# A change to a kernel

A Trainium2 kernel in Tile. Each change is traced through the code before it is run; then its result is given, and at the end why.

## The inputs

From the reference program:

~~~python
D_MODEL = 1024
BATCH = 1
SEQ = 512
DEPTH = 2
N_MIXERS = 2
N_RET = (DEPTH + 1) // 2
N_FOX = DEPTH // 2
D_PLE = 256
D_FF = 2816
EPS = 1e-6
RET_DK = 256
RET_HEADS = D_MODEL // RET_DK
RET_DV = 2 * RET_DK
RET_CHUNK = 128
ROPE_BASE = 10000.0
RET_IN = RET_HEADS * (2 * RET_DK + 2 * RET_DV)
FOX_DH = 64
FOX_HEADS = D_MODEL // FOX_DH
FOX_BLOCK = 128
FOX_IN = 3 * FOX_HEADS * FOX_DH + FOX_HEADS
kernel_name = "hybrid_retention_forgetting_attention_macaron"
_drawn_inputs = setup_inputs
def setup_inputs(seed: int = 0) -> dict:
    key = jax.random.key(seed)
    ks = jax.random.split(key, 14)
    f32 = jnp.float32
    nrm = lambda k, shape, fan: jax.random.normal(k, shape, f32) * (fan ** -0.5)
    return {
        "x": jax.random.normal(ks[0], (BATCH, SEQ, D_MODEL), f32),
        "p": jax.random.normal(ks[1], (DEPTH, BATCH, SEQ, D_PLE), f32),
        "norm_w": 1.0 + 0.02 * jax.random.normal(ks[2], (DEPTH, 4, D_MODEL), f32),
        "ffn_w_in": nrm(ks[3], (DEPTH, 2, D_MODEL, 2 * D_FF), D_MODEL),
        "ffn_w_out": nrm(ks[4], (DEPTH, 2, D_FF, D_MODEL), D_FF),
        "ret_w_in": nrm(ks[5], (N_RET, D_MODEL, RET_IN), D_MODEL),
        "ret_gn_w": 1.0 + 0.02 * jax.random.normal(ks[6], (N_RET, RET_HEADS, RET_DV), f32),
        "ret_w_out": nrm(ks[7], (N_RET, RET_HEADS * RET_DV, D_MODEL), RET_HEADS * RET_DV),
        "fox_w_in": nrm(ks[8], (N_FOX, D_MODEL, FOX_IN), D_MODEL),
        "fox_b_f": jax.random.uniform(ks[9], (N_FOX, FOX_HEADS), f32, 1.0, 4.0),
        "fox_w_out": nrm(ks[10], (N_FOX, D_MODEL, D_MODEL), D_MODEL),
        "ple_w_proj": nrm(ks[11], (DEPTH, D_PLE, D_MODEL), D_PLE),
        "ple_w_gate": nrm(ks[12], (DEPTH, D_MODEL, D_MODEL), D_MODEL),
        "final_norm_w": 1.0 + 0.02 * jax.random.normal(ks[13], (D_MODEL,), f32),
    }
def setup_inputs(seed=0):
    import zlib
    import numpy as np
    out = dict(_drawn_inputs(seed))
    spreads = {}
    factors = {}
    for name, (base, spread) in spreads.items():
        noise = np.random.default_rng([zlib.crc32(name.encode()), seed]).standard_normal(out[name].shape)
        drawn = base * np.exp(spread * noise) if base else spread * noise
        out[name] = __import__('jax').numpy.asarray(drawn.astype(out[name].dtype))
    for name, factor in factors.items():
        out[name] = (out[name] * factor).astype(out[name].dtype)
    return out
~~~

## The kernel

This version passes the check below. Parts that the changes do not touch are left out, as marked.

~~~python
import math
from contextlib import ExitStack
import numpy as np
import concourse.bass as bass
import concourse.tile as tile
from concourse import mybir
from concourse._compat import with_exitstack
from concourse.masks import make_identity
F32 = mybir.dt.float32
F32R = mybir.dt.float32r
AF = mybir.ActivationFunctionType
ALU = mybir.AluOpType
AX = mybir.AxisListType
P = 128
S = 512
D = 1024
KB = D // P
NT = S // P
DFF = 2816
NF = DFF // P
EPS = 1e-6
# ... lines 22 to 34 stand in the diff
            hi = self.split_pool.tile([P, 1024], F32R, name="whi")
# ... lines 36 to 45 stand in the diff
        self.used += 1
        return self.ready[self.used - 1]
@with_exitstack
def trunk(ctx, tc, a):
    nc = tc.nc
    ctx.enter_context(tc.manual_schedule(engines={mybir.EngineType.PE}))
    const = ctx.enter_context(tc.tile_pool(name="const", bufs=1))
    hpool = ctx.enter_context(tc.tile_pool(name="hpool", bufs=1))
    hnpool = ctx.enter_context(tc.tile_pool(name="hnpool", bufs=KB))
    wraw = ctx.enter_context(tc.tile_pool(name="wraw", bufs=3))
    wsplit = ctx.enter_context(tc.tile_pool(name="wsplit", bufs=LOOKAHEAD + 1))
    tmp = ctx.enter_context(tc.tile_pool(name="tmp", bufs=7))
    stat = ctx.enter_context(tc.tile_pool(name="stat", bufs=1))
    psum = ctx.enter_context(tc.tile_pool(name="psum", bufs=8, space=bass.MemoryType.PSUM))
    dram = ctx.enter_context(tc.tile_pool(name="dram", bufs=1, space=bass.MemoryType.DRAM))
    W = Weights(nc, wraw, wsplit)
    ffn_src = []
    for i in range(4):
        ins = [(a["ffn_w_in"][i, m], a["ffn_w_in"][i, NF + m]) for m in range(NF)]
        outs = [
            [a["ffn_w_out"][i, m][:, k0 * P : k1 * P] for k0, k1 in ((0, 8), (8, 16), (16, 22))]
            for m in range(KB)
        ]
        ffn_src.append((ins, outs))
    ret_qk = [[a["ret_qk"][c] for c in (2 * h, 2 * h + 1, 8 + 2 * h, 9 + 2 * h)] for h in range(RH)]
# ... lines 71 to 77 stand in the diff
    ple_p = [[a["ple_proj"][l, c] for c in range(2)] for l in range(2)]
    def plan_ffn(i):
        for g, u in ffn_src[i][0]:
            W.plan += [g, u]
        for cs in ffn_src[i][1]:
            W.plan += cs
    def plan_ple(l):
        for m in range(KB):
            if m % 4 == 0:
                W.plan.append(ple_p[l][m // 4])
            W.plan.append(ple_g[l][m])
# ... lines 89 to 135 stand in the diff
            nc.vector.tensor_tensor(out=lo, in0=src, in1=hi.bitcast(F32), op=ALU.subtract)
        else:
            nc.scalar.activation(hi, src, AF.Identity, scale=scale)
            nc.vector.scalar_tensor_tensor(
                out=lo, in0=src, scalar=scale, in1=hi.bitcast(F32), op0=ALU.mult, op1=ALU.subtract
            )
    def mm3(out, wh, wl, xh, xl, first, last):
# ... lines 143 to 171 stand in the diff
            for j in range(NT):
                nc.tensor.matmul(
                    total[:, 2 * j : 2 * j + 2], self.acc[:, j * P : (j + 1) * P], ones[:, 0:2],
                    start=True, stop=True,
                )
            self.c = stat.tile([P, NT], F32, name="cols")
            rsqrt(self.c, total[:, 0 : 2 * NT : 2], 1.0 / D, cols=True)
            return self.c
    def rsqrt(out, src, scale, cols=False):
        if cols:
            n = out.shape[1]
            v, t = (stat.tile([P, n], F32, name=x)[:, :] for x in ("cv", "ct"))
        else:
            v, t = temp(), temp()
        nc.vector.tensor_scalar(out=v, in0=src, scalar1=scale, scalar2=EPS, op0=ALU.mult, op1=ALU.add)
        nc.scalar.activation(t, v, AF.Sqrt)
        nc.vector.reciprocal(out, t)
        nc.vector.tensor_tensor(out=t, in0=out, in1=out, op=ALU.mult)
        nc.vector.tensor_tensor(out=t, in0=t, in1=v, op=ALU.mult)
        nc.vector.tensor_scalar(out=t, in0=t, scalar1=-0.5, scalar2=1.5, op0=ALU.mult, op1=ALU.add)
        nc.vector.tensor_tensor(out=out, in0=out, in1=t, op=ALU.mult)
    def proj(src, n):
        wh, wl = W.take(src)
        o = bank()
        for k in range(KB):
# ... lines 197 to 214 stand in the diff
                ahi.append(hi)
# ... lines 216 to 223 stand in the diff
                    finish(*held)
                held = (g, u)
            finish(*held)
            for m, cs in enumerate(outs):
                o = bank()
                k = 0
                for c in cs:
                    wh, wl = W.take(c)
                    for j in range(c.shape[1] // P):
# ... lines 233 to 242 stand in the diff
                o = bank()
# ... lines 244 to 250 stand in the diff
        os = [bank() for _ in range(NT)]
        for c in range(4):
            wh, wl = W.take(srcs[c])
            for j in range(2):
                k = 2 * c + j
                js = slice(j * S, (j + 1) * S)
                for t in range(NT):
                    ts_ = slice(t * P, (t + 1) * P)
# ... lines 259 to 263 left out
    def retention(n, nxt):
        with tc.tile_pool(name="ret", bufs=1, reuse_waits="tile") as pool:
            cs = pool.tile([P, S], F32, name="cos")
# ... lines 267 to 270 left out
            def rotate(x1, x2):
                out = []
                for s, (p, q, op) in enumerate(((cs, sn, ALU.subtract), (sn, cs, ALU.add))):
                    t1, t2 = temp(), temp()
                    nc.vector.tensor_tensor(out=t1, in0=x1, in1=p, op=ALU.mult)
                    nc.vector.tensor_tensor(out=t2, in0=x2, in1=q, op=ALU.mult)
                    nc.vector.tensor_tensor(out=t1, in0=t1, in1=t2, op=op)
                    hi = pool.tile([P, S], F32R, name="qkhi", bufs=4)
                    lo = pool.tile([P, S], F32R, name="qklo", bufs=4)
# ... lines 280 to 286 stand in the diff
                    nc.scalar.activation(sq, os[d], AF.Square)
                    if acc is None:
                        acc = sq
                    else:
# ... lines 291 to 298 stand in the diff
                rn = pool.tile([P, S], F32, name="rn")
                rsqrt(rn, r2, 1.0 / S)
                nc.vector.tensor_tensor(out=rn, in0=rn, in1=n.r, op=ALU.mult)
                return rn
            y = None
            for hd in range(RH):
                dk = pool.tile([P, S], F32, name="decay", bufs=2)
# ... lines 306 to 319 left out
                    hi = pool.tile([P, S], F32R, name="vhi", bufs=NT)
                    lo = pool.tile([P, S], F32R, name="vlo", bufs=NT)
# ... lines 322 to 324 left out
                for j in range(NT):
                    w = S - j * P
                    s = bank()
                    for b in range(2):
                        ks, qs = slice(j * P, (j + 1) * P), slice(j * P, S)
                        mm3(s[:, :w], kk[b][0][:, ks], kk[b][1][:, ks], q[b][0][:, qs], q[b][1][:, qs],
                            b == 0, b == 1)
                    t1 = temp()
                    nc.vector.scalar_tensor_tensor(
                        out=t1[:, :w], in0=s[:, :w], scalar=rk2[:, j : j + 1], in1=dk[:, :w],
                        op0=ALU.mult, op1=ALU.mult,
                    )
                    hi = pool.tile([P, w], F32R, name=f"uhi{j}")
# ... lines 338 to 379 stand in the diff
                    nc.vector.scalar_tensor_tensor(
                        out=t1, in0=os[d], scalar=gnw[:, 4 * hd + d : 4 * hd + d + 1], in1=rn,
# ... lines 382 to 541 stand in the diff
                t1 = temp()
                nc.sync.dma_start(out=t1, in_=pv[b])
                hi = pool.tile([P, S], F32R, name=f"phi{b}")
                lo = pool.tile([P, S], F32R, name=f"plo{b}")
# ... lines 546 to 577 stand in the diff
    ple(0, norms[3], norms[4])
# ... lines 579 to 593 stand in the diff
    ang = (np.arange(S, dtype=np.float32)[None, :] * inv[:, None]).astype(np.float32).astype(np.float64)
    rot = np.stack([np.cos(ang), np.sin(ang)]).astype(np.float32)
    lg = np.log1p(-np.exp2(-5.0 - np.arange(RH)))
    d = np.arange(S)[None, :] - np.arange(P)[:, None]
    decay = np.where(d[None] >= 0, np.exp(lg[:, None, None] * np.maximum(d, 0)[None]), 0.0) / 16.0
    return rot, decay.astype(np.float32)
def _layout(x, p, norm_w, ffn_w_in, ffn_w_out, ret_w_in, ret_gn_w, ret_w_out,
            fox_w_in, fox_b_f, fox_w_out, ple_w_proj, ple_w_gate, final_norm_w):
    c = np.ascontiguousarray
    def tiles(w):
# ... lines 604 to 611 left out
    small = np.concatenate(
# ... lines 613 to 618 left out
        axis=1,
    )
    wi, wo = ffn_w_in.reshape(4, D, 2 * DFF), ffn_w_out.reshape(4, DFF, D)
    rw, fx = ret_w_in[0], fox_w_in[0]
    rot, decay = _constants()
    return {
# ... lines 625 to 627 left out
        "rot": rot,
        "decay": decay,
        "ffn_w_in": np.stack([tiles(wi[i]) for i in range(4)]),
        "ffn_w_out": np.stack([tiles(wo[i]) for i in range(4)]),
        "ret_qk": c(tiles(rw[:, :2048])),
        "ret_v": c(wide(rw[:, 2048:4096])),
        "ret_g": c(tiles(rw[:, 4096:])),
# ... lines 635 to 641 stand in the diff
            [
                ple_w_proj[i].reshape(2, P, 2, 4, P).transpose(2, 1, 3, 0, 4).reshape(2, P, 1024)
                for i in range(2)
            ]
        ),
    }
def kernel(**inputs):
# ... lines 649 to 652 left out
    aps = {
        k: nc.dram_tensor(f"in_{k}", v.shape, mybir.dt.from_np(v.dtype), kind="ExternalInput").ap()
        for k, v in arrays.items()
    }
    aps["outT"] = nc.dram_tensor("outT", (D, S), F32, kind="ExternalOutput").ap()
# ... lines 658 to 661 left out
~~~

## The check

Each version is built for the chip and then run in the instruction-level simulator with its race detector on. The run must end, and the outputs must be finite and agree with the reference within bounds. A version can fail by a data race, a semaphore race, a deadlock, NaN or inf, wrong values, a read of memory that it has not written, or a refusal by the build. The simulator fills memory that was never written with NaN and refuses most reads of bytes that still belong to an earlier tile. Tile gives a tile its slot at its first write; tiles of one tag take their slots in the order in which the code first writes them, while other ready work may be reordered; a deadlock over slots is found when the kernel is built. The race detector takes semaphore waits and drains, with what follows from them, as order. Queue order serves between TensorE's matmuls and transposes, except in the row-tile case below; on another engine it does not order a compute instruction's write after an earlier compute instruction's read, whatever the distance. It also counts as data races, when nothing orders them, two engines on one PSUM bank and 32-partition quadrant, reads included; two matmuls from different row tiles of one tiling mode into one bank and quadrant; and two Pool instructions in which different Q7 cores both read or both write the same 16 partitions, the cores being counted from each operand's start partition. A wait on an engine's compute instruction covers its earlier compute instructions. Most reads of SBUF or PSUM bytes last written under another tensor's name are refused, padding included.

## Change 1, to the kernel above

~~~diff
--- before.py
+++ after.py
@@ -22,13 +22,16 @@
 RH = 4
 FH = 16
 LOOKAHEAD = 3
+KEPT = 6
 class Weights:
     def __init__(self, nc, raw_pool, split_pool):
         self.nc, self.raw_pool, self.split_pool = nc, raw_pool, split_pool
         self.plan, self.ready, self.used = [], [], 0
+        self.low = nc.vector
+        self.limit = None
     def emit(self, upto):
         nc = self.nc
-        while len(self.ready) < min(upto, len(self.plan)):
+        while len(self.ready) < min(upto, self.limit):
             src = self.plan[len(self.ready)]
             n = src.shape[1]
             raw = self.raw_pool.tile([P, 1024], F32, name="wraw")
@@ -36,10 +39,30 @@
             lo = self.split_pool.tile([P, 1024], F32R, name="wlo")
             nc.sync.dma_start(out=raw[:, :n], in_=src)
             nc.scalar.copy(hi[:, :n], raw[:, :n])
-            nc.vector.tensor_tensor(
+            self.low.tensor_tensor(
                 out=lo[:, :n], in0=raw[:, :n], in1=hi[:, :n].bitcast(F32), op=ALU.subtract
             )
             self.ready.append((hi, lo))
+    def emit_parts(self, count, width):
+        nc = self.nc
+        tiles = [
+            (
+                self.raw_pool.tile([P, 1024], F32, name="wraw"),
+                self.split_pool.tile([P, 1024], F32R, name="whi"),
+                self.split_pool.tile([P, 1024], F32R, name="wlo"),
+            )
+            for _ in range(count)
+        ]
+        for c in range(0, 1024, width):
+            cs = slice(c, c + width)
+            for src, (raw, hi, lo) in zip(self.plan, tiles):
+                nc.sync.dma_start(out=raw[:, cs], in_=src[:, cs])
+                nc.vector.tensor_copy(hi[:, cs], raw[:, cs])
+                nc.vector.tensor_tensor(
+                    out=lo[:, cs], in0=raw[:, cs], in1=hi[:, cs].bitcast(F32), op=ALU.subtract
+                )
+            yield
+        self.ready += [(hi, lo) for _, hi, lo in tiles]
     def take(self, src):
         assert self.plan[self.used] is src
         self.emit(self.used + 1 + LOOKAHEAD)
@@ -71,7 +94,7 @@
     ret_v = [[a["ret_v"][h][:, c * 1024 : (c + 1) * 1024] for c in range(4)] for h in range(RH)]
     ret_g = [[a["ret_g"][4 * h + c] for c in range(4)] for h in range(RH)]
     ret_o = [[a["ret_o"][h, c] for c in range(4)] for h in range(RH)]
-    fox_qk = [[a["fox_qk"][p], a["fox_qk"][8 + p]] for p in range(8)]
+    fox_qk = [[a["fox_qk"][8 + p], a["fox_qk"][p]] for p in range(8)]
     fox_v = [[a["fox_v"][h][:, c * 1024 : (c + 1) * 1024] for c in range(4)] for h in range(2)]
     fox_o = [[a["fox_o"][h, c] for c in range(4)] for h in range(2)]
     ple_g = [[a["ple_gate"][l, m] for m in range(KB)] for l in range(2)]
@@ -89,47 +112,43 @@
     plan_ffn(0)
     for h in range(RH):
         W.plan += ret_qk[h] + ret_v[h]
-        if h == 0:
-            W.plan += ret_g[0]
-        else:
-            W.plan += ret_o[h - 1] + ret_g[h]
-    W.plan += ret_o[RH - 1]
+        if 0 < h < RH - 1:
+            W.plan += ret_o[h - 1]
+        W.plan += ret_g[h]
+    W.plan += ret_o[RH - 2] + ret_o[RH - 1]
     plan_ffn(1)
     plan_ple(0)
     plan_ffn(2)
-    W.plan += fox_v[0] + fox_qk[0]
+    W.plan.append(a["fox_f"])
+    W.plan += fox_v[0]
     for p in range(8):
-        if p < 7:
-            W.plan += fox_qk[p + 1]
-        else:
-            W.plan += fox_o[0]
-        if p == 4:
+        W.plan += fox_qk[p]
+        if p == 5:
             W.plan += fox_v[1]
-    W.plan += fox_o[1]
+    W.plan += fox_o[0] + fox_o[1]
     plan_ffn(3)
     plan_ple(1)
+    W.limit = len(W.plan) - KEPT
     h = [hpool.tile([P, S], F32, name=f"h{b}") for b in range(KB)]
     small = const.tile([P, 89], F32, name="small")
-    nc.sync.dma_start(out=small, in_=a["small"])
+    nc.scalar.dma_start(out=small, in_=a["small"])
     nw = lambda n: small[:, n * 8 : n * 8 + 8]
     fw = small[:, 64:72]
     gnw = small[:, 72:88]
     bf = small[0:FH, 88:89]
     xv = a["xT"].rearrange("(b p) t -> b p t", p=P)
-    for b in range(2):
-        nc.sync.dma_start(out=h[b], in_=xv[b])
-    W.emit(1)
-    for b in range(2, 5):
-        nc.sync.dma_start(out=h[b], in_=xv[b])
-    W.emit(2)
-    for b in range(5, KB):
-        nc.sync.dma_start(out=h[b], in_=xv[b])
+    for b in range(KB):
+        nc.scalar.dma_start(out=h[b], in_=xv[b])
     ones = const.tile([P, P], F32, name="ones")
     nc.vector.memset(ones, 1.0)
+    ones_r = const.tile([P, P], F32R, name="ones_r")
+    nc.vector.memset(ones_r.bitcast(F32), 1.0)
+    ident = const.tile([P, P], F32, name="ident")
+    make_identity(nc, ident)
     def bank():
         return psum.tile([P, S], F32, name="bank")
-    def temp():
-        return tmp.tile([P, S], F32, name="tmp")
+    def temp(dtype=F32):
+        return tmp.tile([P, S], dtype, name="tmp")
     def split(src, hi, lo, scale=None):
         if scale is None:
             nc.scalar.copy(hi, src)
@@ -143,29 +162,37 @@
         nc.tensor.matmul(out, wh, xh, start=first, stop=False)
         nc.tensor.matmul(out, wh, xl, start=False, stop=False)
         nc.tensor.matmul(out, wl, xh, start=False, stop=last)
+    def over_features(acc):
+        hi, lo = temp(F32R), temp(F32R)
+        split(acc, hi, lo)
+        total = bank()
+        nc.tensor.matmul(total, ones_r, hi, start=True, stop=False)
+        nc.tensor.matmul(total, ones_r, lo, start=False, stop=True)
+        return total
     class Norm:
-        def __init__(self, gain, split_it=True):
-            self.gain, self.split_it = gain, split_it
-            self.hi, self.lo, self.acc = [], [], None
+        def __init__(self, gain):
+            self.gain, self.hi, self.lo, self.acc = gain, [], [], None
+        def halves(self, b):
+            hi = hnpool.tile([P, S], F32R, name="hnhi")
+            lo = hnpool.tile([P, S], F32R, name="hnlo")
+            split(h[b], hi, lo, self.gain[:, b : b + 1])
+            self.hi.append(hi)
+            self.lo.append(lo)
+        def square(self, b, ts_=slice(0, S)):
+            if self.acc is None:
+                self.acc = stat.tile([P, S], F32, name="acc")
+            if b == 0:
+                nc.scalar.activation(self.acc[:, ts_], h[b][:, ts_], AF.Square)
+            else:
+                sq = temp()[:, ts_]
+                nc.scalar.activation(sq, h[b][:, ts_], AF.Square)
+                nc.gpsimd.tensor_tensor(out=self.acc[:, ts_], in0=self.acc[:, ts_], in1=sq, op=ALU.add)
         def block(self, b):
-            if self.split_it:
-                hi = hnpool.tile([P, S], F32R, name="hnhi")
-                lo = hnpool.tile([P, S], F32R, name="hnlo")
-                split(h[b], hi, lo, self.gain[:, b : b + 1])
-                self.hi.append(hi)
-                self.lo.append(lo)
-            if b == 0:
-                self.acc = stat.tile([P, S], F32, name="acc")
-                nc.scalar.activation(self.acc, h[b], AF.Square)
-            else:
-                sq = temp()
-                nc.scalar.activation(sq, h[b], AF.Square)
-                nc.gpsimd.tensor_tensor(out=self.acc, in0=self.acc, in1=sq, op=ALU.add)
+            self.halves(b)
+            self.square(b)
         def rows(self):
             self.r = stat.tile([P, S], F32, name="rows")
-            total = bank()
-            nc.tensor.matmul(total, ones, self.acc, start=True, stop=True)
-            rsqrt(self.r, total, 1.0 / D)
+            rsqrt(self.r, over_features(self.acc), 1.0 / D)
             return self.r
         def columns(self):
             total = bank()
@@ -197,18 +224,15 @@
             ks = slice(k * P, (k + 1) * P)
             mm3(o, wh[:, ks], wl[:, ks], n.hi[k], n.lo[k], k == 0, k == KB - 1)
         return o
-    def residual(b, o, scale):
-        nc.vector.scalar_tensor_tensor(out=h[b], in0=o, scalar=scale, in1=h[b], op0=ALU.mult, op1=ALU.add)
     def ffn(i, n, nxt):
         ins, outs = ffn_src[i]
         with tc.tile_pool(name=f"ffn{i}", bufs=NF, reuse_waits="tile") as pool:
             ahi, alo = [], []
             def finish(g, u):
-                tg, tu, sg = temp(), temp(), temp()
-                nc.vector.tensor_tensor(out=tg, in0=g, in1=n.r, op=ALU.mult)
-                nc.scalar.activation(sg, tg, AF.Silu)
-                nc.vector.tensor_tensor(out=tu, in0=u, in1=n.r, op=ALU.mult)
-                nc.vector.tensor_tensor(out=sg, in0=sg, in1=tu, op=ALU.mult)
+                sg = temp()
+                nc.vector.tensor_tensor(out=sg, in0=g, in1=n.r, op=ALU.mult)
+                nc.scalar.activation(sg, sg, AF.Silu)
+                nc.vector.tensor_tensor(out=sg, in0=u, in1=sg, op=ALU.mult)
                 hi = pool.tile([P, S], F32R, name="ahi")
                 lo = pool.tile([P, S], F32R, name="alo")
                 split(sg, hi, lo)
@@ -216,8 +240,16 @@
                 alo.append(lo)
             held = None
             for m, (gs, us) in enumerate(ins):
-                g = proj(gs, n)
-                u = proj(us, n)
+                if i == 0 and m == 0:
+                    (gh, gl), (uh, ul) = W.take(gs), W.take(us)
+                    g, u = bank(), bank()
+                    for k in range(KB):
+                        ks = slice(k * P, (k + 1) * P)
+                        mm3(g, gh[:, ks], gl[:, ks], n.hi[k], n.lo[k], k == 0, k == KB - 1)
+                        mm3(u, uh[:, ks], ul[:, ks], n.hi[k], n.lo[k], k == 0, k == KB - 1)
+                else:
+                    g = proj(gs, n)
+                    u = proj(us, n)
                 if m == 0:
                     n.rows()
                 else:
@@ -233,10 +265,14 @@
                         js = slice(j * P, (j + 1) * P)
                         mm3(o, wh[:, js], wl[:, js], ahi[k], alo[k], k == 0, k == NF - 1)
                         k += 1
-                residual(m, o, 0.5)
+                t1 = temp()
+                nc.vector.scalar_tensor_tensor(
+                    out=t1, in0=o, scalar=0.5, in1=n.r, op0=ALU.mult, op1=ALU.mult
+                )
+                nc.vector.tensor_tensor(out=h[m], in0=h[m], in1=t1, op=ALU.add)
                 nxt.block(m)
-    def out_part(srcs, yhi, ylo, nxt):
-        for c in range(4):
+    def out_part(srcs, yhi, ylo, nxt, chunks=range(4)):
+        for c in chunks:
             wh, wl = W.take(srcs[c])
             for j in range(2):
                 m = 2 * c + j
@@ -244,7 +280,7 @@
                 for k in range(4):
                     ks = slice((4 * j + k) * P, (4 * j + k + 1) * P)
                     mm3(o, wh[:, ks], wl[:, ks], yhi[k], ylo[k], k == 0, k == 3)
-                residual(m, o, 1.0)
+                nc.vector.tensor_tensor(out=h[m], in0=o, in1=h[m], op=ALU.add)
                 if nxt is not None:
                     nxt.block(m)
     def v_part(srcs, n):
@@ -280,7 +316,7 @@
                     split(t1, hi, lo)
                     out.append((hi, lo))
                 return out
-            def normed(os, hd):
+            def squares(os):
                 acc = None
                 for d in range(4):
                     sq = temp()
@@ -291,8 +327,7 @@
                         nc.gpsimd.tensor_tensor(out=acc, in0=acc, in1=sq, op=ALU.add)
                 return acc
             def head_scale(acc):
-                total = bank()
-                nc.tensor.matmul(total, ones, acc, start=True, stop=True)
+                total = over_features(acc)
                 r2 = temp()
                 nc.vector.tensor_tensor(out=r2, in0=total, in1=n.r, op=ALU.mult)
                 nc.vector.tensor_tensor(out=r2, in0=r2, in1=n.r, op=ALU.mult)
@@ -338,42 +373,34 @@
                     lo = pool.tile([P, w], F32R, name=f"ulo{j}")
                     split(t1[:, :w], hi, lo)
                     u.append((hi, lo))
-                def gates():
-                    sg = []
-                    for c in range(4):
-                        g = proj(ret_g[hd][c], n)
-                        if c == 1 and hd > 0:
-                            yield None
-                        t1 = temp()
-                        nc.vector.tensor_tensor(out=t1, in0=g, in1=n.r, op=ALU.mult)
-                        s_ = pool.tile([P, S], F32, name="sg", bufs=4)
-                        nc.scalar.activation(s_, t1, AF.Silu)
-                        sg.append(s_)
-                    yield sg
-                def pv():
-                    os = []
-                    for d in range(4):
-                        o = bank()
-                        ds_ = slice(d * P, (d + 1) * P)
-                        for j in range(NT):
-                            mm3(o[:, j * P : S], v[j][0][:, ds_], v[j][1][:, ds_], u[j][0], u[j][1],
-                                j == 0, j == NT - 1)
-                        os.append(o)
-                    return os
-                if hd == 0:
-                    (sg,) = gates()
-                    os = pv()
-                    acc = normed(os, hd)
-                    pending = (os, acc, sg)
-                    rn = head_scale(acc)
-                else:
+                sg = []
+                def gate(c):
+                    g = proj(ret_g[hd][c], n)
+                    t1 = temp()
+                    nc.vector.tensor_tensor(out=t1, in0=g, in1=n.r, op=ALU.mult)
+                    s_ = pool.tile([P, S], F32, name="sg", bufs=4)
+                    nc.scalar.activation(s_, t1, AF.Silu)
+                    sg.append(s_)
+                early = 0 if 0 < hd < RH - 1 else 2
+                if not early:
                     out_part(ret_o[hd - 1], y[0], y[1], None)
-                    os = pv()
-                    acc = normed(os, hd)
-                    it = gates()
-                    next(it)
-                    rn = head_scale(acc)
-                    sg = next(it)
+                for c in range(early):
+                    gate(c)
+                os = []
+                for d in range(4):
+                    o = bank()
+                    ds_ = slice(d * P, (d + 1) * P)
+                    for j in range(NT):
+                        mm3(o[:, j * P : S], v[j][0][:, ds_], v[j][1][:, ds_], u[j][0], u[j][1],
+                            j == 0, j == NT - 1)
+                    os.append(o)
+                acc = squares(os)
+                gate(early)
+                rn = head_scale(acc)
+                for c in range(early + 1, 4):
+                    gate(c)
+                if hd == RH - 1:
+                    out_part(ret_o[hd - 1], y[0], y[1], None)
                 y = ([], [])
                 for d in range(4):
                     t1 = temp()
@@ -382,160 +409,200 @@
                         op0=ALU.mult, op1=ALU.mult,
                     )
                     nc.vector.tensor_tensor(out=t1, in0=t1, in1=sg[d], op=ALU.mult)
-                    hi = pool.tile([P, S], F32R, name="yhi", bufs=4)
-                    lo = pool.tile([P, S], F32R, name="ylo", bufs=4)
+                    hi = pool.tile([P, S], F32R, name="yhi", bufs=8)
+                    lo = pool.tile([P, S], F32R, name="ylo", bufs=8)
                     split(t1, hi, lo)
                     y[0].append(hi)
                     y[1].append(lo)
             out_part(ret_o[RH - 1], y[0], y[1], nxt)
     def forgetting(n, nxt):
+        H = 64
         with tc.tile_pool(name="fox", bufs=1, reuse_waits="tile") as pool:
-            ident = pool.tile([P, P], F32, name="ident")
-            make_identity(nc, ident)
-            rq8 = pool.tile([P, NT], F32, name="rq8")
             cdram = dram.tile([FH, S], F32, name="cdram")
-            fraw = temp()[:, : KB * FH]
-            nc.sync.dma_start(out=fraw, in_=a["fox_f"])
-            fhi = wsplit.tile([P, 1024], F32R, name="whi")
-            flo = wsplit.tile([P, 1024], F32R, name="wlo")
-            nc.vector.memset(fhi.bitcast(F32), 0.0)
-            nc.vector.memset(flo.bitcast(F32), 0.0)
-            v3 = lambda t: t.rearrange("p (k c) -> p k c", k=KB)[:, :, 0:FH]
-            f3 = fraw.rearrange("p (k c) -> p k c", k=KB)
-            nc.scalar.copy(v3(fhi), f3)
-            nc.vector.tensor_tensor(out=v3(flo), in0=f3, in1=v3(fhi).bitcast(F32), op=ALU.subtract)
-            fz = bank()
-            for k in range(KB):
-                ks = slice(k * P, (k + 1) * P)
-                mm3(fz, fhi[:, ks], flo[:, ks], n.hi[k], n.lo[k], k == 0, k == KB - 1)
-            def cumulative():
-                z, e, u_, l = (temp()[0:FH] for _ in range(4))
-                nc.vector.tensor_tensor(out=z, in0=fz[0:FH], in1=n.r[0:FH], op=ALU.mult)
-                nc.scalar.activation(e, z, AF.Abs, bias=bf)
-                nc.scalar.activation(e, e, AF.Exp, scale=-1.0)
-                nc.vector.tensor_scalar(out=u_, in0=e, scalar1=1.0, scalar2=None, op0=ALU.add)
-                nc.scalar.activation(l, u_, AF.Ln)
-                t_ = temp()[0:FH]
-                nc.vector.tensor_scalar(out=t_, in0=u_, scalar1=-1.0, scalar2=None, op0=ALU.add)
-                nc.vector.tensor_tensor(out=e, in0=e, in1=t_, op=ALU.subtract)
-                nc.vector.reciprocal(u_, u_)
-                nc.vector.tensor_tensor(out=e, in0=e, in1=u_, op=ALU.mult)
-                nc.vector.tensor_tensor(out=l, in0=l, in1=e, op=ALU.add)
-                nc.vector.tensor_scalar(out=z, in0=z, scalar1=bf, scalar2=0.0, op0=ALU.add, op1=ALU.min)
-                c0 = pool.tile([FH, S], F32, name="c0")
-                c1 = pool.tile([FH, S], F32, name="c1")
-                nc.vector.tensor_tensor(out=c0, in0=z, in1=l, op=ALU.subtract)
-                cur, new = c0, c1
-                d = 1
-                while d < S:
-                    nc.scalar.copy(new[:, 0:d], cur[:, 0:d])
-                    nc.vector.tensor_tensor(out=new[:, d:S], in0=cur[:, d:S], in1=cur[:, 0 : S - d], op=ALU.add)
-                    cur, new = new, cur
-                    d *= 2
-                nc.sync.dma_start(out=cdram, in_=cur)
+            W.low = nc.gpsimd
+            fz = proj(a["fox_f"], n)
+            n.rows()
+            n.columns()
+            z, e, u_, l, t_ = (temp()[0:FH] for _ in range(5))
+            nc.vector.tensor_tensor(out=z, in0=fz[0:FH], in1=n.r[0:FH], op=ALU.mult)
+            nc.scalar.activation(e, z, AF.Abs, bias=bf)
+            nc.scalar.activation(e, e, AF.Exp, scale=-1.0)
+            nc.vector.tensor_scalar(out=u_, in0=e, scalar1=1.0, scalar2=None, op0=ALU.add)
+            nc.scalar.activation(l, u_, AF.Ln)
+            nc.vector.tensor_scalar(out=t_, in0=u_, scalar1=-1.0, scalar2=None, op0=ALU.add)
+            nc.vector.tensor_tensor(out=e, in0=e, in1=t_, op=ALU.subtract)
+            nc.vector.reciprocal(u_, u_)
+            nc.vector.tensor_tensor(out=e, in0=e, in1=u_, op=ALU.mult)
+            nc.vector.tensor_tensor(out=l, in0=l, in1=e, op=ALU.add)
+            nc.vector.tensor_scalar(out=z, in0=z, scalar1=bf, scalar2=0.0, op0=ALU.add, op1=ALU.min)
+            cur, new = temp()[0:FH], temp()[0:FH]
+            nc.vector.tensor_tensor(out=cur, in0=z, in1=l, op=ALU.subtract)
+            d = 1
+            while d < S:
+                nc.scalar.copy(new[:, 0:d], cur[:, 0:d])
+                nc.vector.tensor_tensor(out=new[:, d:S], in0=cur[:, d:S], in1=cur[:, 0 : S - d], op=ALU.add)
+                cur, new = new, cur
+                d *= 2
+            nc.sync.dma_start(out=cdram, in_=cur)
             def v_block(half):
                 vs = v_part(fox_v[half], n)
-                if half == 0:
-                    n.rows()
-                    n.columns()
-                    nc.vector.tensor_scalar(out=rq8, in0=n.c, scalar1=0.125, scalar2=None, op0=ALU.mult)
-                    cumulative()
-                v = []
+                out = []
                 for t in range(NT):
-                    hi = pool.tile([P, S], F32R, name="vhi", bufs=NT)
-                    lo = pool.tile([P, S], F32R, name="vlo", bufs=NT)
-                    split(vs[t], hi, lo, n.c[:, t : t + 1])
-                    v.append((hi, lo))
-                return v
-            def qk(p):
+                    vt = pool.tile([P, 8, 2, H], F32R, name="vt", bufs=NT)
+                    split(vs[t].rearrange("p (h d) -> p h d", h=8), vt[:, :, 0, :], vt[:, :, 1, :], n.c[:, t : t + 1])
+                    out.append(vt)
+                return out
+            own = [slice(0, H), slice(H, P)]
+            def k_part(p):
                 o = proj(fox_qk[p][0], n)
-                qhi = pool.tile([P, S], F32R, name="qhi")
-                qlo = pool.tile([P, S], F32R, name="qlo")
-                split(o, qhi, qlo)
+                t1 = temp()
+                nc.vector.tensor_tensor(out=t1, in0=o, in1=n.r, op=ALU.mult)
+                klo = pool.tile([P, S], F32R, name="klo")
+                khi = []
+                for e in range(2):
+                    kh = pool.tile([P, S], F32R, name=f"khi{e}")
+                    nc.scalar.copy(kh[own[e]], t1[own[e]])
+                    nc.scalar.copy(kh[own[1 - e]], t1[own[e]])
+                    nc.vector.tensor_tensor(
+                        out=klo[own[e]], in0=t1[own[e]], in1=kh[own[e]].bitcast(F32), op=ALU.subtract
+                    )
+                    khi.append(kh)
+                return khi, klo
+            def q_part(p):
                 o = proj(fox_qk[p][1], n)
                 t1 = temp()
-                nc.vector.tensor_tensor(out=t1, in0=o, in1=n.r, op=ALU.mult)
-                khi = pool.tile([P, S], F32R, name="khi")
-                klo = pool.tile([P, S], F32R, name="klo")
-                split(t1, khi, klo)
-                return qhi, qlo, khi, klo
-            def scores(p, e, x):
-                qhi, qlo, khi, klo = x
-                rows = slice(64 * e, 64 * e + 64)
-                cb = pool.tile([P, S], F32, name="cb", bufs=3)
-                nc.sync.dma_start(out=cb, in_=cdram[2 * p + e : 2 * p + e + 1, :].to_broadcast([P, S]))
-                st = pool.tile([P, 3 * NT], F32, name=f"sm{e}")
+                nc.vector.scalar_tensor_tensor(
+                    out=t1, in0=o, scalar=H ** -0.5, in1=n.r, op0=ALU.mult, op1=ALU.mult
+                )
+                out = []
+                for e in range(2):
+                    q = pool.tile([P, S], F32R, name=f"q{e}")
+                    nc.scalar.copy(q[own[e]], t1[own[e]])
+                    nc.vector.tensor_tensor(
+                        out=q[own[1 - e]], in0=t1[own[e]], in1=q[own[e]].bitcast(F32), op=ALU.subtract
+                    )
+                    out.append(q)
+                return out
+            def scores(p, q, k):
+                khi, klo = k
+                shared = bank()
                 ps = []
-                for i in range(NT):
-                    w = (i + 1) * P
-                    qs = slice(i * P, (i + 1) * P)
-                    s = bank()
-                    mm3(s[:, :w], qhi[rows, qs], qlo[rows, qs], khi[rows, :w], klo[rows, :w], True, True)
-                    t1 = pool.tile([P, w], F32, name=f"p{e}{i}")
-                    nc.vector.scalar_tensor_tensor(
-                        out=t1, in0=s[:, :w], scalar=rq8[:, i : i + 1], in1=cb[:, :w],
-                        op0=ALU.mult, op1=ALU.subtract,
+                for e in range(2):
+                    cb = pool.tile([P, S], F32, name="cb", bufs=2)
+                    cm = pool.tile([P, S], F32, name="cm", bufs=2)
+                    nc.sync.dma_start(out=cb, in_=cdram[2 * p + e : 2 * p + e + 1, :].to_broadcast([P, S]))
+                    nc.gpsimd.affine_select(
+                        out=cm.rearrange("p (i k) -> p i k", i=NT), in_=cb.rearrange("p (i k) -> p i k", i=NT),
+                        compare_op=ALU.is_ge, fill=3.0e38, base=0, pattern=[[0, NT], [-1, P]],
+                        channel_multiplier=1,
                     )
-                    dg = t1[:, i * P : w]
-                    nc.gpsimd.affine_select(
-                        out=dg, in_=dg, compare_op=ALU.is_ge, fill=-3.0e38, base=0,
-                        pattern=[[-1, P]], channel_multiplier=1,
-                    )
-                    nc.vector.tensor_reduce(out=st[:, i : i + 1], in_=t1, axis=AX.X, op=ALU.max, negate=True)
-                    nc.scalar.activation(
-                        t1, t1, AF.Exp, bias=st[:, i : i + 1], accum_out=st[:, NT + i : NT + i + 1]
-                    )
-                    nc.vector.reciprocal(st[:, 2 * NT + i : 2 * NT + i + 1], st[:, NT + i : NT + i + 1])
-                    nc.vector.tensor_scalar(
-                        out=t1, in0=t1, scalar1=st[:, 2 * NT + i : 2 * NT + i + 1], scalar2=None, op0=ALU.mult
-                    )
-                    ps.append(t1)
+                    st = pool.tile([P, 5 * NT], F32, name=f"sm{e}")
+                    two, one = bank(), bank()
+                    where = {
+                        0: two[:, 0:P], 1: shared[:, 2 * P * e : 2 * P * (e + 1)], 2: two[:, P:S], 3: one
+                    }
+                    for i in (0, 2, 1, 3):
+                        w = (i + 1) * P
+                        qs = slice(i * P, w)
+                        nc.tensor.matmul(where[i], q[e][:, qs], khi[e][:, :w], start=True, stop=False)
+                        nc.tensor.matmul(where[i], q[e][own[e], qs], klo[own[e], :w], start=False, stop=True)
+                    mine = [None] * NT
+                    for i in (0, 2, 1, 3):
+                        w, b = (i + 1) * P, i * P
+                        col = lambda c: st[:, c * NT + i : c * NT + i + 1]
+                        t1 = pool.tile([P, w], F32, name=f"p{e}{i}")
+                        s = where[i]
+                        if i > 0:
+                            nc.vector.tensor_tensor_reduce(
+                                out=t1[:, :b], in0=s[:, :b], in1=cb[:, :b], scale=1.0, scalar=-3.0e38,
+                                op0=ALU.subtract, op1=ALU.max, accum_out=col(0),
+                            )
+                        nc.vector.tensor_tensor_reduce(
+                            out=t1[:, b:], in0=s[:, b:], in1=cm[:, b:w], scale=1.0,
+                            scalar=col(0) if i > 0 else -3.0e38,
+                            op0=ALU.subtract, op1=ALU.max, accum_out=col(1),
+                        )
+                        nc.vector.tensor_scalar(out=col(2), in0=col(1), scalar1=-1.0, scalar2=None, op0=ALU.mult)
+                        nc.scalar.activation(t1, t1, AF.Exp, bias=col(2), accum_out=col(3))
+                        nc.vector.reciprocal(col(4), col(3))
+                        nc.vector.tensor_scalar(out=t1, in0=t1, scalar1=col(4), scalar2=None, op0=ALU.mult)
+                        mine[i] = t1
+                    ps.append(mine)
                 return ps
             def turn(e, ps):
-                out = []
+                at = {0: 0, 1: S, 3: S + 3 * P, 2: 2 * S}
+                hi = pool.tile([P, 10 * P], F32R, name=f"thi{e}")
+                lo = pool.tile([P, 10 * P], F32R, name=f"tlo{e}")
+                for js in ((0,), (1, 3), (2,)):
+                    o = bank()
+                    c = 0
+                    for j in js:
+                        for i in range(j, NT):
+                            nc.tensor.transpose(o[:, c : c + P], ps[i][:, j * P : (j + 1) * P], ident)
+                            c += P
+                    ts_ = slice(at[js[0]], at[js[0]] + c)
+                    split(o[:, :c], hi[:, ts_], lo[:, ts_])
+                return [(hi[:, at[j] : at[j] + S - j * P], lo[:, at[j] : at[j] + S - j * P]) for j in range(NT)]
+            def attend(p, e, v, pt, y):
+                o = bank()
+                hd = 2 * (p % 4) + e
                 for j in range(NT):
-                    w = S - j * P
-                    o = bank()
-                    for i in range(j, NT):
-                        nc.tensor.transpose(
-                            o[:, (i - j) * P : (i - j + 1) * P], ps[i][:, j * P : (j + 1) * P], ident
-                        )
-                    hi = pool.tile([P, w], F32R, name=f"thi{e}{j}")
-                    lo = pool.tile([P, w], F32R, name=f"tlo{e}{j}")
-                    split(o[:, :w], hi, lo)
-                    out.append((hi, lo))
-                return out
+                    vt = v[j][:, hd, :, :].rearrange("p a d -> p (a d)")
+                    nc.tensor.matmul(o[:, j * P : S], vt, pt[j][0], start=j == 0, stop=False)
+                    nc.tensor.matmul(o[:, j * P : S], vt, pt[j][1], start=False, stop=j == NT - 1)
+                t1 = temp()
+                nc.scalar.copy(t1[0:H], o[H:P])
+                nc.vector.tensor_tensor(out=y[own[e]], in0=o[0:H], in1=t1[0:H], op=ALU.add)
             yhi, ylo = [], []
-            def attend(p, v, pts):
-                cols = slice((p % 4) * P, (p % 4 + 1) * P)
-                hi = pool.tile([P, S], F32R, name="ohi", bufs=8)
-                lo = pool.tile([P, S], F32R, name="olo", bufs=8)
-                for e in range(2):
-                    o = bank()
-                    for j in range(NT):
-                        mm3(o[:, j * P : S], v[j][0][:, cols], v[j][1][:, cols], pts[e][j][0], pts[e][j][1],
-                            j == 0, j == NT - 1)
-                    rows = slice(64 * e, 64 * e + 64)
-                    split(o[rows], hi[rows], lo[rows])
+            def split_y(y):
+                hi = pool.tile([P, S], F32R, name="ohi", bufs=7)
+                lo = pool.tile([P, S], F32R, name="olo", bufs=7)
+                split(y, hi, lo)
                 yhi.append(hi)
                 ylo.append(lo)
             v = v_block(0)
-            x = qk(0)
-            sm = [scores(0, e, x) for e in range(2)]
+            k = k_part(0)
+            q = q_part(0)
+            sm = scores(0, q, k)
+            old = None
             for p in range(8):
-                if p < 7:
-                    x = qk(p + 1)
+                y = temp() if old else None
+                last = p == 7
+                if last:
+                    out_part(fox_o[0], yhi[0:4], ylo[0:4], None, range(1))
                 else:
-                    out_part(fox_o[0], yhi[0:4], ylo[0:4], None)
+                    k = k_part(p + 1)
+                if old:
+                    attend(p - 1, 0, v, old[0], y)
+                new = [turn(0, sm[0])]
+                if last:
+                    out_part(fox_o[0], yhi[0:4], ylo[0:4], None, range(1, 2))
+                else:
+                    q = q_part(p + 1)
+                if old:
+                    attend(p - 1, 1, v, old[1], y)
+                    split_y(y)
                 if p == 4:
                     v = v_block(1)
-                pts = [turn(e, sm[e]) for e in range(2)]
-                if p < 7:
-                    sm = [scores(p + 1, e, x) for e in range(2)]
-                attend(p, v, pts)
+                new.append(turn(1, sm[1]))
+                if not last:
+                    sm = scores(p + 1, q, k)
+                old = new
+            out_part(fox_o[0], yhi[0:4], ylo[0:4], None, range(2, 4))
+            y = temp()
+            for e in range(2):
+                attend(7, e, v, old[e], y)
+            split_y(y)
+            W.low = nc.vector
             out_part(fox_o[1], yhi[4:8], ylo[4:8], nxt)
-    def ple(l, n, nxt):
-        with tc.tile_pool(name=f"ple{l}", bufs=1, reuse_waits="tile") as pool:
+    def ple(l, n, nxt, parts=1):
+        w = S // parts
+        with ExitStack() as pools:
+            pool = pools.enter_context(tc.tile_pool(name=f"ple{l}", bufs=1, reuse_waits="tile"))
+            if parts > 1:
+                W.emit(W.limit)
+                W.split_pool = pools.enter_context(tc.tile_pool(name="wkept", bufs=KEPT, reuse_waits="tile"))
+                W.limit = len(W.plan)
             phi, plo = [], []
             pv = a["pT"][l].rearrange("(b p) t -> b p t", p=P)
             for b in range(2):
@@ -546,32 +613,81 @@
                 split(t1, hi, lo)
                 phi.append(hi)
                 plo.append(lo)
-            wp = None
-            def finish(m, g, o):
-                t1, t2 = temp(), temp()
-                nc.vector.tensor_tensor(out=t1, in0=g, in1=n.r, op=ALU.mult)
-                nc.scalar.activation(t1, t1, AF.Sigmoid)
-                nc.vector.tensor_tensor(out=t2, in0=o, in1=t1, op=ALU.mult)
-                nc.vector.tensor_tensor(out=h[m], in0=h[m], in1=t2, op=ALU.add)
-                nxt.block(m)
-            held = None
-            for m in range(KB):
-                if m % 4 == 0:
-                    wp = W.take(ple_p[l][m // 4])
-                g = proj(ple_g[l][m], n)
-                o = bank()
-                for k in range(2):
-                    ks = slice(((m % 4) * 2 + k) * P, ((m % 4) * 2 + k + 1) * P)
-                    mm3(o, wp[0][:, ks], wp[1][:, ks], phi[k], plo[k], k == 0, k == 1)
-                if m == 0:
-                    n.rows()
-                else:
-                    finish(*held)
-                held = (m, g, o)
-            finish(*held)
-    norms = [Norm(nw(i)) for i in range(8)] + [Norm(fw, split_it=False)]
+            ws = {}
+            def weights(src):
+                if id(src) not in ws:
+                    ws[id(src)] = W.take(src)
+                return ws[id(src)]
+            for part in range(parts):
+                ts_ = slice(part * w, (part + 1) * w)
+                def finish(m, g, o):
+                    t1, t2 = temp()[:, :w], temp()[:, :w]
+                    nc.vector.tensor_tensor(out=t1, in0=g, in1=n.r[:, ts_], op=ALU.mult)
+                    nc.scalar.activation(t1, t1, AF.Sigmoid)
+                    nc.vector.tensor_tensor(out=t2, in0=o, in1=t1, op=ALU.mult)
+                    nc.vector.tensor_tensor(out=h[m][:, ts_], in0=h[m][:, ts_], in1=t2, op=ALU.add)
+                    if parts == 1:
+                        nxt.block(m)
+                    else:
+                        nxt.square(m, ts_)
+                held = None
+                for m in range(KB):
+                    wp = weights(ple_p[l][m // 4])
+                    wh, wl = weights(ple_g[l][m])
+                    both = bank() if parts > 1 else None
+                    g = both[:, :w] if parts > 1 else bank()
+                    for k in range(KB):
+                        ks = slice(k * P, (k + 1) * P)
+                        mm3(g, wh[:, ks], wl[:, ks], n.hi[k][:, ts_], n.lo[k][:, ts_], k == 0, k == KB - 1)
+                    o = both[:, w:] if parts > 1 else bank()
+                    for k in range(2):
+                        ks = slice(((m % 4) * 2 + k) * P, ((m % 4) * 2 + k + 1) * P)
+                        mm3(o, wp[0][:, ks], wp[1][:, ks], phi[k][:, ts_], plo[k][:, ts_], k == 0, k == 1)
+                    if m == 0 and part == 0:
+                        n.rows()
+                    if held:
+                        finish(*held)
+                    if m == 1 and part > 0:
+                        store(nxt, slice(ts_.start - w, ts_.start))
+                    held = (m, g, o)
+                finish(*held)
+            if parts > 1:
+                store(nxt, ts_)
+    def store(n, ts_):
+        w = ts_.stop - ts_.start
+        nb = w // P
+        total = bank()
+        for j in range(nb):
+            nc.tensor.matmul(
+                total[:, 2 * j : 2 * j + 2], n.acc[:, ts_.start + j * P : ts_.start + (j + 1) * P], ones[:, 0:2],
+                start=True, stop=True,
+            )
+        r = stat.tile([P, nb], F32, name="last")
+        rsqrt(r, total[:, 0 : 2 * nb : 2], 1.0 / D, cols=True)
+        diag = temp()[:, :w]
+        nc.vector.tensor_tensor(
+            out=diag.rearrange("p (j t) -> p j t", j=nb), in0=ident.unsqueeze(1).to_broadcast([P, nb, P]),
+            in1=r.unsqueeze(2).to_broadcast([P, nb, P]), op=ALU.mult,
+        )
+        rows = bank()
+        nc.tensor.matmul(rows[:, :w], ones, diag, start=True, stop=True)
+        ov = a["outT"].rearrange("(b p) t -> b p t", p=P)
+        for b in range(KB):
+            o = temp()[:, :w]
+            nc.vector.scalar_tensor_tensor(
+                out=o, in0=h[b][:, ts_], scalar=fw[:, b : b + 1], in1=rows[:, :w], op0=ALU.mult, op1=ALU.mult
+            )
+            nc.sync.dma_start(out=ov[b][:, ts_], in_=o)
+    norms = [Norm(nw(i)) for i in range(8)] + [Norm(fw)]
+    first = W.emit_parts(2, 2 * P)
     for b in range(KB):
-        norms[0].block(b)
+        if b % 2 == 0:
+            next(first)
+        norms[0].halves(b)
+    for _ in first:
+        pass
+    for b in range(KB):
+        norms[0].square(b)
     ffn(0, norms[0], norms[1])
     retention(norms[1], norms[2])
     ffn(1, norms[2], norms[3])
@@ -579,15 +695,7 @@
     ffn(2, norms[4], norms[5])
     forgetting(norms[5], norms[6])
     ffn(3, norms[6], norms[7])
-    ple(1, norms[7], norms[8])
-    r = norms[8].rows()
-    ov = a["outT"].rearrange("(b p) t -> b p t", p=P)
-    for b in range(KB):
-        o = temp()
-        nc.vector.scalar_tensor_tensor(
-            out=o, in0=h[b], scalar=fw[:, b : b + 1], in1=r, op0=ALU.mult, op1=ALU.mult
-        )
-        nc.sync.dma_start(out=ov[b], in_=o)
+    ple(1, norms[7], norms[8], parts=2)
 def _constants():
     half = 128
     inv = (np.float32(10000.0) ** (-np.arange(half, dtype=np.float32) / np.float32(half))).astype(np.float32)
@@ -635,7 +743,7 @@
         "ret_o": c(outp(ret_w_out[0])),
         "fox_qk": c(tiles(fx[:, :2048])),
         "fox_v": c(wide(fx[:, 2048:3072])),
-        "fox_f": c(fx[:, 3072:].reshape(KB, P, FH).transpose(1, 0, 2).reshape(P, KB * FH)),
+        "fox_f": c(np.tile(fx[:, 3072:], 8).reshape(KB, P, P).transpose(1, 0, 2).reshape(P, KB * P)),
         "fox_o": c(outp(fox_w_out[0])),
         "ple_gate": np.stack([tiles(ple_w_gate[i]) for i in range(2)]),
         "ple_proj": np.stack(
~~~

### Trace

1. Hunks, in order.
- `KEPT`, `W.low`, `W.limit`: emission stops 6 entries before the end of the plan.
- `emit_parts`: the first two weights are loaded in four 256-column pieces (tags wraw, whi, wlo).
- `fox_qk` is swapped to k, q, and the plan is reordered.
- `small` and `h` load on the scalar queue; `ones_r` (F32R) and `ident` become constants.
- `temp(dtype)`, `over_features`, `Norm.halves` and `Norm.square` are new.
- ffn: the second `n.r` factor moves to the residual; the first g and u are interleaved.
- retention: gate order changes; yhi and ylo go to bufs 8.
- forgetting is rewritten: hi/lo stacked by partition halves, shared score banks, `tensor_tensor_reduce`, a GpSimd low split, ohi bufs 7.
- ple gains `parts=2`, the `wkept` pool and `store`; `fox_f` is tiled to 128 columns.

2. Does the plan match the takes (`assert self.plan[self.used] is src`)?
- Retention: head 0 takes g0; heads 1 and 2 take `ret_o[hd-1]`, then the gates; head 3 takes the gates, o2, then o3. This matches the plan.
- Fox plan: f, v0, qk0..qk5, v1, qk6, qk7, o0, o1. Trip p=4 takes k5, q5, then `v_block(1)`; p=6 takes k7, q7; p=7 takes o0[0], o0[1]; then o0[2:4] and o1. This matches.
- `a["fox_f"]` is the same dict entry in plan and take, so `is` holds.

3. `ones_r` is allocated F32R, and its only writer is `nc.vector.memset(ones_r.bitcast(F32), 1.0)` over the whole tile before `over_features` reads it. 1.0 is exact in any rounding. With `start=True`, then `start=False`, `total` is ones·(hi+lo), the former sum. On a float32r operand written through an F32 view the Trainium skill does not say; a refusal here is possible and not shown.

4. ffn algebra: before, silu(g·r)·(u·r) summed over features. r depends on the token (column) only, so `t1 = (o·0.5)·n.r` is equal. `n.r` sits in tag "rows" (bufs 1); the next norm's `rows()` comes after the ffn, so the late read finds it live. Each new vector op has one PSUM input.

5. `emit_parts(2, 256)` yields four times, at b=0,2,4,6; `for _ in first` runs the final `self.ready +=`. It holds 2 of 3 wraw slots and 2 of 4 whi slots. `take(gs)` emits to entry 4, `take(us)` to entry 5; entry 4 needs slot 0, released by matmuls needing only entries 0 and 1. No cycle forms.

6. Kept weights. ple(1) plans p0, g0..g3, p1, g4..g7: 10 entries. limit = len−6 leaves p0, g0, g1, g2 in wsplit (4 slots) and g3, p1, g4..g7 in `wkept` (6 slots). All ten stay live over both parts, 4+6=10. In ple(0) at m=0, p0 is held until m=3 while g0..g3 rotate through three slots, and p1 waits only on a g tile.

7. PSUM start flags. The Trainium skill, PSUM — Partial Sum Buffer, states that a first matmul clears the written-bits of the whole bank on the 32-partition quadrants it writes, not the data.
- `two`: i=0 runs start and stop before i=2 starts; i=0's data stays.
- `shared`: e=0 columns 0:256 close before e=1 starts at 256:512.
- `both`: g (columns 0:256) finishes 24 matmuls before o starts.
- `attend`: j=0 writes 0:512 with start; j=1..3 accumulate on set bits.
Vector reads of `shared` against the later e=1 matmuls are two engines within one tile, which Tile serializes per bank.

8. Do row tiles collide in `scores`? The second matmul uses `q[e][own[e]]` and `klo[own[e]]`, 64 rows. In `two` and `one` all 64-row matmuls share one row tile. In `shared`, e=0 uses rows 0:64 and e=1 rows 64:128, one bank, the pair that the same PSUM page forbids unsynchronised. Between them stand the e=0 vector reads `in0=s[:, :b]` of `where[1]`, which wait on the e=0 matmuls. The first e=1 matmul into `shared` waits on those reads by the bank rule. The e=1 64-row matmul follows in TensorE program order. The chain is semaphore waits plus that last queue step; this is the thinnest ordering in the change.

9. Score values. `q[e]` holds hi on `own[e]` and lo on the other half; `khi[e]` holds hi on both. The first matmul gives qhi·khi+qlo·khi, the second qhi·klo. The two SBUF inputs of each subtract start on the same partition. `cm` keeps `cb` where p−k ≥ 0 and fills 3e38, so s−3e38 is finite, and Exp of about −3e38 is expected to give 0. The max seed for i>0 is `col(0)`, written just before. `st` has 20 columns, the largest index is 4·4+3=19.

10. `turn`: offsets 0:512, 512:896, 896:1024 (j=3) and 1024:1280 (j=2) fill 10·128. In group (1,3), c reaches 384+128=512. Does `thi0` get rewritten while `old[0]` is needed? `attend(p-1, 0)` precedes `turn(0)`, and `attend(p-1, 1)` precedes `turn(1)`. `v_block(1)` at p=4 follows both attends of pair 3. `attend` sums o[0:64] (vhi·p) and o[64:128] (vlo·p), with one PSUM input.

11. ohi bufs 7: y0..y6 are live after p=7; y7 needs y0's slot, freed by `range(2, 4)`, written before `split_y`. tmp has 7 slots: the cumulative block takes 5+2, and `y` is first written only in `attend`, living across two more temps. yhi bufs 8 holds y2 and y3 together. PSUM in head 3: os (4) stay live while gate, total and `out_part` banks rotate; `scores` needs 3 banks at a time.

12. SBUF per partition, in KiB. Fixed: h 16, hn 32, wraw 12, wsplit 32, tmp 14, stat about 4.3, const about 1.9; 112.2.
- ffn: 88, total 200.2; the growth is 1.
- ret: cos/sin 4, qk 16, rn 2, decay 4, v 16, u 10, sg 8, y 32; 92, total 204.2, within 5 KiB of about 208. In bytes: const 384+3·512=1920, stat 4096+4·32=4224, pools 108544, ret 94208; 208896 against about 212,800. Tiles in omitted retention lines cannot be added.
- fox: vt 16, k 6, q 4, cb/cm 8, p 10, thi/tlo 20, o 28; 92, the same margin.
- ple1: 8+48.

13. `store`: `square` fills `acc` per half, b=0 writing each slice first. Part 0 is stored at m=1 of part 1, after `finish(*held)` closed part 0. `held` resets per part. `diag` = ident·r, and ones·diag gives r of each token on all rows. nb=2 and tags cv/ct are sized to the maximum. GpSimd `W.low` reads and writes SBUF only, all from partition 0.

14. No printed line forces a failure. Ranked possibilities: a build refusal (the F32R memset view, `tensor_tensor_reduce` with a pointer seed, a 4 KiB space margin), then a row-tile race on `shared`. The riskiest new access is the e=1 64-row matmul into `shared`, closed by the e=0 read `out=t1[:, :b], in0=s[:, :b]` between the two. The forecast is a pass.

Verdict before the run: it passes the check (chance of passing: 62 in 100).

### Result

The version passed the check.

## Why change 1 passed

A near version deadlocked:

~~~text
DeadlockException: Deadlock detected!
Tile whi_15853 (needed by I-15856, InstTensorCopy from kernel.py::41) is waiting for a slot of tag 'whi' (without tag= or offset=, a tile's tag is its name) of pool 'wkept' (bufs=6); all of that tag's slots are held by whi_15650, whi_15656, whi_15710, whi_15755, whi_15801, whi_15847.
If the tiles on a line above must be live at the same time, raise bufs= for their tag or give some of them another tag.
  line 765, in kernel: with tile.TileContext(nc) as tc:
~~~

From that version to this one:

~~~diff
--- before.py
+++ after.py
@@ -601,4 +601,5 @@
             pool = pools.enter_context(tc.tile_pool(name=f"ple{l}", bufs=1, reuse_waits="tile"))
             if parts > 1:
+                W.emit(W.limit)
                 W.split_pool = pools.enter_context(tc.tile_pool(name="wkept", bufs=KEPT, reuse_waits="tile"))
                 W.limit = len(W.plan)
~~~

The tightest place is the last `ple`, called with `parts=2`. `weights()` caches each tile, so all ten weights (p0, g0..g3, p1, g4..g7) stay live from part 0 into part 1. That needs ten slots per tag: 4 in `wsplit` (`bufs=LOOKAHEAD + 1`) and 6 in `wkept` (`bufs=KEPT`). The rule comes from the code and the message: tiles live together cannot outnumber their tag's slots.

The last `take` of ffn 3 calls `self.emit(self.used + 1 + LOOKAHEAD)`, which emits only three entries ahead: p0, g0, g1. `W.emit(W.limit)` emits g2 into the fourth `wsplit` slot before `W.split_pool` is switched, which leaves exactly six for `wkept`.

The near version lacks that line, so g2 also goes to `wkept`, seven tiles for six slots. The message shows this: whi_15853 waits while six tiles hold tag 'whi' of pool 'wkept'. The waiting tile, the seventh in plan order after g2, g3, p1, g4, g5 and g6, is g7, written by `nc.scalar.copy(hi[:, :n], raw[:, :n])`. The earliest release, g2's, comes at m=2 of part 1. Bank tiles are first written in code order, so that `both` follows part 0's m=7 bank, whose first matmul needs g7. The build found the cycle, so no program resulted.

The simulator pass settles nothing about the chip (not run).

The trace in hindsight. Step 6 decided it with 4+6=10, but credited `limit` alone for g2 sitting in `wsplit`; look-ahead emits three entries, and `W.emit(W.limit)`, never quoted, adds the fourth.

Step 5, "`take(gs)` emits to entry 4, `take(us)` to entry 5", is false in its own numbering from 0: entries 3 and 4. Step 4, "Each new vector op has one PSUM input", is false: `out=h[m], in0=h[m], in1=t1` has none. Step 12's "stat about 4.3" disagrees with its own 4224 bytes, about 4.1 KiB, so its totals 112.2, 200.2 and 204.2 should read 112.0, 200.0 and 204.0; its fox sum also leaves out the two small `st` tiles. None of these alters the outcome.

Step 12 rested on left-out retention lines; step 4 on where `rows()` stands in them. The result settles that the build accepts the `ones_r` memset view, the `col(0)` seed and the space totals, and that the detector found no row-tile race on `shared`.

To carry over. When a change switches a look-ahead emitter to another pool midway, count how many entries the look-ahead has emitted at the switch, not what the limit allows. Compare the remainder that stays live together with the new pool's `bufs`.
